# A change to a kernel

A Trainium2 kernel in raw Bass. Each change is traced through the code before it is run; then its result is given, and at the end why.

## The inputs

From the reference program:

~~~python
D_MODEL = 2048
BATCH = 1
SEQ = 256
DEPTH = 1
N_MEM = 256
NORM_EPS = 1e-6
NEG_INF = -1e30
A_HEADS = 12
A_KV_HEADS = 4
A_HEAD_DIM = 64
A_WIDTH = A_HEADS * A_HEAD_DIM
A_KV_WIDTH = A_KV_HEADS * A_HEAD_DIM
WINDOW = 128
BLOCK = 128
ROPE_THETA = 10000.0
R_HEADS = 12
R_HEAD_DIM = 64
R_WIDTH = R_HEADS * R_HEAD_DIM
DECAY_LORA = 64
ICLR_LORA = 64
N_DIR = 2
GN_EPS = 64e-5
R_SHIFT_WIDTH = 3 * R_WIDTH + N_DIR * DECAY_LORA + N_DIR * ICLR_LORA
X_HEADS = 4
X_HEAD_DIM = 128
X_WIDTH = X_HEADS * X_HEAD_DIM
N_BRANCH = 3
IN_WIDTH = (2 * A_WIDTH + 2 * A_KV_WIDTH + R_SHIFT_WIDTH + R_WIDTH
            + 2 * X_WIDTH + N_BRANCH * D_MODEL)
_first_inputs = first_inputs
_narrow_inputs = first_inputs
N_META = 16
POOL_WIDTH = D_MODEL
POOL_WINDOWS = (2, 4, 8, 16)
POOL_GROUPS = len(POOL_WINDOWS)
POOL_GROUP_DIM = POOL_WIDTH // POOL_GROUPS
LRU_WIDTH = D_MODEL
LRU_HEAD_DIM = 256
LRU_HEADS = LRU_WIDTH // LRU_HEAD_DIM
CONV_WIDTH = 4
LRU_C = 8.0
D_FF = 4 * D_MODEL
def setup_inputs(seed=0):
    out = dict(first_inputs(seed))
    for name, value in second_inputs(seed + 1).items():
        if name != "x":
            out[name + "_2"] = value
    for name, value in third_inputs(seed + 2).items():
        if name != "x":
            out[name + "_3"] = value
    return out
def setup_inputs(seed=0):
    import zlib
    import numpy as np
    out = dict(_drawn_inputs(seed))
    spreads = {}
    factors = {'meta_tokens_2': 8.0,
     'norm1_g_2': 8.0,
     'w_in_2': 3.139,
     'pool_w_2': 3.396,
     'pool_scale_2': 8.0,
     'conv_w_2': 64.0,
     'conv_b_2': 64.0,
     'gate_a_w_2': 64.0,
     'gate_a_b_2': 64.0,
     'gate_x_w_2': 64.0,
     'gate_x_b_2': 64.0,
     'lru_lambda_2': 64.0,
     'w_out_2': 3.13,
     'norm2_g_2': 64.0,
     'ln1_b_3': 2.698}
    for name, (base, spread) in spreads.items():
        noise = np.random.default_rng([zlib.crc32(name.encode()), seed]).standard_normal(out[name].shape)
        drawn = base * np.exp(spread * noise) if base else spread * noise
        out[name] = __import__('jax').numpy.asarray(drawn.astype(out[name].dtype))
    for name, factor in factors.items():
        out[name] = (out[name] * factor).astype(out[name].dtype)
    return out
~~~

## The kernel

This version passes the check below. Parts that the changes do not touch are left out, as marked.

~~~python
import numpy as np
import concourse.bass as bass
from concourse import mybir
from contextlib import ExitStack
P = 128
D = 2048
KT = D // P
T = 256
META = 16
TM = META + T
NB = T // P
HALF = KT // 2
UNIT = HALF * P
RING = 4
A_HEADS, A_KV, HD = 12, 4, 64
A_T = A_HEADS * HD // P
KV_T = A_KV * HD // P
R_HEADS = 12
PAIRS = R_HEADS * HD // P
# ... lines 20 to 22 left out
X_HEADS = 4
X_T = X_HEADS
# ... lines 25 to 43 left out
STREAM = [("plain", 14), ("mem_kv", 8), ("attn", 30), ("rwkv", 24), ("merge_a", 40), ("merge_b", 6), ("wout1", 16),
# ... lines 45 to 48 left out
for _name, _n in STREAM:
    FIRST[_name] = N_TILES
    N_TILES += _n
COUNT = dict(STREAM)
# ... lines 53 to 58 stand in the diff
ATTN_TILES = [("shift", k) for k in range(ATTN_BEFORE)] + [x for unit in ATTN_UNITS for x in unit]
BESIDE = 1 + 3
MERGE_A = 10
GO_START, GO_PREP, GO_GRAM, GO_LEVEL, GO_STEP = 8, 24, 3, 1, 1
SHIFT_TILE = 5
# ... lines 64 to 72 left out
PCOL = {}
N_PARAM = 0
for _name, _n in PARAMS:
    PCOL[_name] = N_PARAM
# ... lines 77 to 85 left out
def constants():
# ... lines 87 to 90 left out
    rot = np.zeros((P, P), f)
# ... lines 92 to 97 left out
    half = HD // 2
    inv = np.float32(10000.0) ** (-np.arange(half, dtype=f) / np.float32(half))
    ang = np.arange(T, dtype=f)[None, :] * inv.astype(f)[:, None]
    cos, sin = (np.tile(fn(ang).astype(f), (4, 1)) for fn in (np.cos, np.sin))
# ... lines 102 to 117 left out
class Steps:
    def __init__(self, sem, names):
        self.sem, self.names = sem, list(names)
        self.place = {n: k for k, n in enumerate(self.names)}
        assert len(self.place) == len(self.names), "a step's name stands twice"
        self.cursor = 0
    def at(self, name, it=None):
        n = self.place[name] + 1
        return n if it is None else it * len(self.names) + n
    def done(self, ins, name):
        assert self.names[self.cursor % len(self.names)] == name, (name, self.names[self.cursor % len(self.names)])
        self.cursor += 1
        ins.then_inc(self.sem, 1)
def need(eng, steps, name, it=None):
    eng.wait_ge(steps.sem, steps.at(name, it))
class Tile:
    def __init__(self, first, t, loops=()):
        self.first, self.t, self.loops = first, t, tuple(loops)
    def sum(self, c, m):
        for reg, per in self.loops:
            c = reg * (per * m) + c
        return c
# ... lines 140 to 163 left out
def build(nc, stream, consts, params, w2, a2, wgu, memT, xT, metaT, out):
    F, R = mybir.dt.float32, mybir.dt.float32r
# ... lines 166 to 168 left out
    with ctx:
        def sem(name):
            return ctx.enter_context(nc.semaphore(name))
        K = 1024
# ... lines 173 to 175 left out
        def at(name, offset, shape, dtype=F):
            size = 4 * int(np.prod(shape[1:]))
            assert offset + size <= slab, (name, offset + size - slab)
            return nc.alloc_sbuf_tensor_at(name, list(shape), dtype, offset=base + offset)
        raw = at("raw", 0, [P, RING, HALF, P])
# ... lines 181 to 183 left out
        par = at("par", 62 * K, [P, N_PARAM])
# ... lines 185 to 188 left out
        hw_sb = at("hw_sb", 72 * K + 384, [P, 24])
        RSTD = 72 * K + 512
        B = 74 * K
        banks = [ctx.enter_context(nc.psum_tensor(f"bank{b}", [P, 512], F)) for b in range(8)]
        def const(name):
            return cst[:, CCOL[name]:CCOL[name] + dict(CONSTS)[name]]
        def col(name, k):
            return par[:, PCOL[name]:PCOL[name] + dict(PARAMS)[name]][:, bass.ds(k, 1)]
        raw_in = [sem(f"raw_in{k}") for k in range(RING)]
        hi_ready, lo_ready, units_used = sem("hi_ready"), sem("lo_ready"), sem("units_used")
        def split_hi(act, tile, units=(0, 1)):
            if not tile.loops and tile.first + tile.t >= N_TILES + PAD:
                return
            for k in units:
                slot = (2 * tile.parity + k) % RING
                g = tile.first + tile.t
                act.wait_ge(raw_in[slot], tile.sum(16 * (g // 2 + 1), 8))
                if not tile.start:
                    act.wait_ge(units_used, tile.units(k + 1 - RING))
                nc.scalar.activation(w_hi[:, slot], raw[:, slot], ACT.Copy).then_inc(hi_ready, 1)
# ... lines 209 to 218 left out
        def product(dst, moving, slot, j, kt, first, last, n=T):
# ... lines 220 to 235 left out
        def plain_phase(pe, phase, moving, bank_free, n=T, before=None, entry=None, after=None, peel=1):
            def body(tile):
                if tile.loops or tile.t >= 2:
                    pe.wait_ge(bank_free, tile.local(1, -1))
                elif entry is not None:
                    entry(tile.t)
                first = not tile.loops and tile.t == 0
                full_tile(pe, tile, moving, n, before if first else None)
                hooked(tile, after)
            run_tiles(pe, phase, 2, body, peel=peel)
# ... lines 246 to 251 left out
        class Norm:
            def __init__(self, name, src, n, g, dst, scratch, rstd=RSTD):
# ... lines 254 to 257 left out
                self.hi, self.lo, self.sums, self.stat, self.rooted, self.known = (
                    sem(f"{name}_{b}") for b in ("hi", "lo", "sums", "stat", "rooted", "known"))
            def act_tile(self, act, kt):
                nc.scalar.activation(self.dst[:, kt, 0], self.src[:, kt], ACT.Identity, scale=col(self.g, kt)).then_inc(self.hi, 1)
# ... lines 262 to 267 left out
            def pool_tile(self, pool, kt):
                pool.wait_ge(self.sums, kt * 2 + 1)
                nc.gpsimd.tensor_tensor(self.sq[:], self.src[:, kt], self.src[:, kt], ALU.mult).then_inc(self.sums, 1)
                pool.wait_ge(self.sums, kt * 2 + 2)
                nc.gpsimd.tensor_tensor(self.acc[:], self.acc[:], self.sq[:], ALU.add).then_inc(self.sums, 1)
            def pool(self, pool, src_ready, before=0):
                pool.wait_ge(src_ready, before + 1)
                self.pool_start(pool)
                with pool.Fori(0, KT) as kt:
                    pool.wait_ge(src_ready, kt + (before + 1))
                    self.pool_tile(pool, kt)
            def pe(self, pe):
                pe.wait_ge(self.sums, 2 * KT + 1)
                nc.tensor.matmul(banks[2][:, 0:self.n], const("ones"), self.acc[:], start=True, stop=True).then_inc(self.stat, 1)
            def act_root(self, act):
                act.wait_ge(self.stat, 1)
                nc.scalar.activation(self.std[:], banks[2][:, 0:self.n], ACT.Sqrt, bias=EPS, scale=1.0 / D).then_inc(self.rooted, 1)
            def dve_rstd(self, v):
                v.wait_ge(self.rooted, 1)
                nc.vector.reciprocal(self.rstd[:], self.std[:]).then_inc(self.known, 1)
                v.wait_ge(self.known, 1)
            def ready(self, pe, k):
                pe.wait_ge(self.lo, HALF * (k + 1))
        hx = at("hx", B, [P, KT, 2, T], R)
        sg = at("sg", B + 32 * K, [P, KT, T])
        pl = at("pl", B + 48 * K, [P, 14, T])
        rkv = at("rkv", B + 62 * K, [P, 20, T])
        mkv = at("mkv", B + 82 * K, [P, 8, T])
        Z = B + 90 * K
# ... lines 297 to 299 left out
        x_norm = Norm("x_norm", x_raw, T, "norm_g", hx, B + 122 * K)
        mem_norm = Norm("mem_norm", mem_raw, T, "mem_norm_g", mem_hl, B + 126 * K, B + 129 * K)
        mem_out, plain_out = (sem(n) for n in ("mem_out", "plain_out"))
        def dve_scaled_phase(v, phase, norm, dst, out_sem, hooks=None, late=None, peel=1):
            rstd = norm.rstd[:, norm.n - T:]
            def body(tile):
                hooked(tile, hooks)
                tile_done(v, tile)
                nc.vector.tensor_tensor(dst[:, tile.local()], banks[tile.parity][:, 0:T], rstd, ALU.mult).then_inc(out_sem, 1)
                split_lo(v, tile.later())
                hooked(tile, late)
            run_tiles(v, phase, 2, body, peel=peel)
        def dve_pre_phase(v, phase, norm, tmp, pre_sem, out_sem, hooks=None):
# ... lines 313 to 328 left out
        def act_split_phase(act, phase, hooks=None, peel=1):
            def body(tile):
                split_hi(act, tile.later())
                hooked(tile, hooks)
            run_tiles(act, phase, 2, body, peel=0 if hooks is None else peel)
# ... lines 334 to 336 left out
        pads_zero, shift_copied, shift_step, agate_pre, agate_out = (
            sem(n) for n in ("pads_zero", "shift_copied", "shift_step", "agate_pre", "agate_out"))
# ... lines 339 to 341 left out
        def act_beside(act, tiles):
            for k in tiles:
                tile, kind, m, n = beside(k)
                split_hi(act, tile.later(), (0,))
                if kind == "silu":
                    act.wait_ge(agate_pre, n + 1)
                    nc.scalar.activation(sg[:, m], sa[:, n % 2], ACT.Silu).then_inc(agate_out, 1)
                split_hi(act, tile.later(), (1,))
        def dve_beside(v, tiles):
            for k in tiles:
# ... lines 352 to 354 left out
                if kind == "silu":
                    if n >= 2:
                        v.wait_ge(agate_out, n - 1)
                    nc.vector.tensor_tensor(sa[:, n % 2], psum, x_norm.rstd[:], ALU.mult).then_inc(agate_pre, 1)
# ... lines 359 to 365 left out
                nc.vector.tensor_tensor(p[:, 1:T + 1], psum, x_norm.rstd[:], ALU.mult).then_inc(shift_copied, 1)
                v.wait_ge(shift_copied, n + 1)
                nc.vector.tensor_tensor(s[:], p[:, 0:T], p[:, 2:T + 2], ALU.add).then_inc(shift_step, 1)
                v.wait_ge(shift_step, 3 * n + 1)
                nc.vector.scalar_tensor_tensor(s[:], s[:], 0.5, p[:, 1:T + 1], ALU.mult, ALU.subtract).then_inc(shift_step, 1)
                v.wait_ge(shift_step, 3 * n + 2)
                nc.vector.scalar_tensor_tensor(rkv[:, m], s[:], col("mu", m), p[:, 1:T + 1], ALU.mult, ALU.add).then_inc(shift_step, 1)
                split_lo(v, tile.later())
        def pe_beside(pe, tiles):
            for k in tiles:
                tile = beside(k)[0]
                if k < 2:
                    pe.wait_ge(mem_out, COUNT["mem_kv"] - 1 + k)
                else:
                    _, kind, _, n = beside(k - 2)
                    pe.wait_ge(agate_pre if kind == "silu" else shift_copied, n + 1)
                full_tile(pe, tile, hx)
        def unit_tiles(u):
            first = ATTN_BEFORE + sum(len(x) for x in ATTN_UNITS[:u])
# ... lines 385 to 391 stand in the diff
        sc = [at(f"sc{b}", Z + 4 * K * b, [P, 4, T]) for b in range(2)]
        pr = [at(f"pr{b}", Z + 8 * K + 4 * K * b, [P, 4, T]) for b in range(2)]
        pt = [at(f"pt{b}", Z + 16 * K + 4 * K * b, [P, 4, T]) for b in range(2)]
        mx = at("mx", Z + 24 * K, [P, 10, 4])
# ... lines 396 to 401 left out
        def exp_names(u):
            return [f"ex{u}"] * (u < len(U_ALL)) + [f"sk{u}"] * (u < A_T)
        at_a = Steps(sem("attn_act"), ["sq0"] + [f"std{b}" for b in range(4)] + ["sq1", "std4", "std5", "sq2", "std6", "std7", "vt", "vm0", "vm1"]
# ... lines 405 to 421 stand in the diff
        def sc_bank(u, h):
            return banks[2 + h] if u < A_T else banks[2 + u % 2]
        def pt_bank(u, h):
            return banks[4 + h] if u < A_T else banks[4 + u % 2]
# ... lines 426 to 432 stand in the diff
                tiles = pl[:, 0:8] if k == 0 else pl[:, 8:12]
            else:
                act.wait_ge(mem_out, X_T)
                tiles = mkv[:, 0:X_T]
            at_a.done(nc.scalar.activation(sq_at[:, (0, 8, 12)[k]:(8, 12, 16)[k]], tiles, ACT.Square), f"sq{k}")
        def pe_stats(pe, which):
            for b in which:
                need(pe, at_a, "sq0" if b < 4 else "sq1" if b < 6 else "sq2")
                if b >= 5:
                    need(pe, at_a, f"std{b - 5}")
                at_p.done(nc.tensor.matmul(banks[STAT_BANK[b]][:], const("bdones" if b < 4 else "ones"), sq_at[:, 2 * b:2 * b + 2],
                                           start=True, stop=True), f"stat{b}")
        def act_roots(act, which):
            for b in which:
                need(act, at_p, f"stat{b}")
                dim = HD if b < 4 else P
                at_a.done(nc.scalar.activation(rs_at[:, 2 * b:2 * b + 2], banks[STAT_BANK[b]][:].rearrange("p (a t) -> p a t", a=2),
                                               ACT.Sqrt, bias=EPS, scale=1.0 / dim), f"std{b}")
        def dve_factors(v, which):
            for b in which:
                need(v, at_a, f"std{b}")
                at_v.done(nc.vector.reciprocal(rs_at[:, 2 * b:2 * b + 2], rs_at[:, 2 * b:2 * b + 2]), f"rstd{b}")
        def dve_normed(v, first, last, name):
            need(v, at_v, f"rstd{last // 2 - 1}")
            for k, ((buf, c), g) in list(enumerate(zip(at_src, at_g)))[first:last]:
                ins = nc.vector.scalar_tensor_tensor(buf[:, c], buf[:, c], col(g, 0), rs_at[:, k], ALU.mult, ALU.mult)
# ... lines 459 to 472 stand in the diff
                    need(act, at_p, f"tr{u - 2}")
                for n in range(len(heads(u))):
                    src = sc[u % 2][:, n] if u < A_T else sc_bank(u, 0)[:, T * n:T * n + T]
                    last = nc.scalar.activation(pr[u % 2][:, n], src, ACT.Exp, bias=ngm[:, u, n:n + 1],
                                                scale=1.0 if u < A_T else P ** -0.5, accum_out=sm[:, u, n:n + 1])
                at_a.done(last, f"ex{u}")
                if u < A_T:
# ... lines 480 to 503 stand in the diff
                    last = nc.tensor.transpose(banks[VT_BANK][:, o:o + P], pl[:, 12 + c, b * P:b * P + P], const("ident"))
# ... lines 505 to 517 stand in the diff
                if u >= 2:
                    w = u - 1 if u < A_T or u == A_T else u - 2
                    if w < A_T:
                        need(pe, at_v, f"mask{w}")
# ... lines 522 to 525 left out
                for r, n, b in heads(u):
                    q = pl[r:r + n, u if u < A_T else 8 + u - A_T, b * P:b * P + P]
                    k = pl[r:r + n, A_T + u // 3, :] if u < A_T else mkv[:, u - A_T, :]
                    last = nc.tensor.matmul(sc_bank(u, r // HD)[:, b * T:b * T + T], q, k, start=True, stop=True)
# ... lines 530 to 535 stand in the diff
                    need(pe, at_a, f"pt{u - 1}")
                for n, (r, _, b) in enumerate(heads(u)):
                    for kb in range(NB):
                        o = kb * T + b * P
                        last = nc.tensor.transpose(pt_bank(u, r // HD)[:, o:o + P], pr[u % 2][:, n, kb * P:kb * P + P], const("ident"))
                at_p.done(last, f"tr{u}")
                pe_beside(pe, others[:1])
# ... lines 543 to 548 stand in the diff
                        c = (2 * (u // 3) + h) * HD if u < A_T else (u - A_T) * P
                        v = (vtok if u < A_T else vmtok)[:, kb, c:c + rows]
                        last = nc.tensor.matmul(pv_bank(u)[h * HD:h * HD + rows, 0:T], v, pt[u % 2][:, 2 * h + kb],
                                                start=kb == 0, stop=kb == NB - 1)
# ... lines 553 to 575 stand in the diff
                    need(v, at_p, f"sc{u}")
                    if u >= 2:
                        need(v, at_a, f"ex{u - 2}")
                    mask = const("amask").rearrange("p (b k) -> p b k", b=NB)
# ... lines 580 to 599 left out
            def scale(u):
# ... lines 601 to 612 left out
                first, second, *others = unit_tiles(u)
                dve_beside(v, [first, second])
                need(v, at_p, f"pv{u}")
                v.wait_ge(agate_out, u + 1)
# ... lines 617 to 627 stand in the diff
                scale(u)
        kkn = at("kkn", B + 54 * K, [P, PAIRS, T])
        yall = kkn[:].rearrange("p a (c i) -> p a c i", c=NCH)
        v_bd = at("v_bd", B + 128 * K, [P, NCH, P])
# ... lines 632 to 647 left out
            w["ml"] = v_bd if d == 0 else at("ml1", o + 19 * K, [P, NCH, P])
            for k, n in enumerate(("s", "sx", "ad", "bb", "kd", "e1", "e2", "e3", "th")):
                w[n] = at(f"{n}_{d}", o + 8 * K + K * k, [P, T])
            dirs.append(w)
# ... lines 652 to 695 stand in the diff
            nc.gpsimd.memset(v_bd[:], 0.0).then_inc(zeroed, 1)
            for d in range(2):
                for m in (dirs[d]["abd"], dirs[d]["rbd"], dirs[d]["bbd"], dirs[d]["kbd"]):
                    nc.gpsimd.memset(m[:], 0.0).then_inc(zeroed, 1)
# ... lines 700 to 702 left out
        rw_o = Steps(sem("rwkv_pool"), ["w2t", "a2t", "vbd"] + [f"{n}{d}" for d in D2 for n in ("kbd", "rbd")]
                     + [f"{n}{d}" for d in D2 for n in ("t0_", "t1_", "ml1_")] + [f"{n}{d}" for d in D2 for n in ("u0_", "u1_")]
                     + [f"ml{l}_{d}" for l in LV if l > 1 for d in D2])
        rw_v = Steps(sem("rwkv_dve"), [f"{n}{d}" for d in D2 for n in ("u", "s", "sx")] + [f"{n}{d}" for d in D2 for n in ("ad", "bb", "t", "kd")]
# ... lines 707 to 713 left out
        rw_a = Steps(sem("rwkv_act"), [f"{n}{d}" for d in D2 for n in ("thw", "tha")] + ["vtok0"]
                     + [f"{n}{d}" for d in D2 for n in ("e1", "e2", "e3")] + [f"btok{d}" for d in D2] + [f"ktok{d}" for d in D2]
                     + [f"X{l}_{d}" for l in LV for d in D2] + [f"SA{s}_{d}" for s in ST for d in D2])
        rw_p = Steps(sem("rwkv_pe"), [f"{n}{d}" for d in D2 for n in ("zw", "za")] + ["vtok0"]
# ... lines 718 to 727 left out
        def dve_pair_tile(v, p, j):
# ... lines 729 to 731 left out
            nc.vector.tensor_tensor(dst, banks[tile.parity][:, 0:T], x_norm.rstd[:], ALU.mult).then_inc(gate_kept, 1)
# ... lines 733 to 941 left out
        def pe_rwkv(pe):
            pe.wait_ge(shift_copied, SHIFT_T)
            pe.wait_ge(agate_pre, A_T + X_T)
            with pe.Fori(0, PAIRS) as p:
# ... lines 946 to 950 left out
                def turned(bank, src):
                    for c in range(NCH):
                        last = nc.tensor.transpose(bank[:, P * c:P * c + P], src[:, c], const("ident"))
                    return last
# ... lines 955 to 961 stand in the diff
                    rw_p.done(nc.tensor.matmul(bank_of(d, 0)[:, 0:T], w2t[h], rkv[h, 18], start=True, stop=True), f"zw{d}")
                    rw_p.done(nc.tensor.matmul(bank_of(d, 1)[:, 0:T], a2t[h], rkv[h, 19], start=True, stop=True), f"za{d}")
                need(pe, rw_o, "vbd", p)
# ... lines 965 to 1061 left out
        t2 = at("gn_t2", G0 + 26 * K, [P, PAIRS, T])
        gn_o = Steps(sem("gn_pool"), ["zero"])
        gn_a = Steps(sem("gn_act"), ["gate", "sq", "std"] + [f"hi{q}" for q in range(5)])
        gn_v = Steps(sem("gn_dve"), ["sum", "mean", "center", "var", "rstd", "yn"]
                     + [f"{n}{p}" for p in range(PAIRS) for n in ("ln", "bonus", "sum", "y")]
                     + [f"lo{q}" for q in range(5)])
        gn_p = Steps(sem("gn_pe"), ["bonus0", "bonus1", "bonus2", "y0", "y1", "y2"])
# ... lines 1069 to 1078 left out
        def act_gn(act):
            need(act, rw_v, f"Y{NCH - 1}_1", PAIRS - 1)
            act.wait_ge(gate_kept, BESIDE * PAIRS)
# ... lines 1082 to 1092 left out
            gn_v.done(nc.vector.tensor_reduce(gsum[:], y24, AX.X, ALU.add), "sum")
# ... lines 1094 to 1127 left out
                gn_p.done(nc.tensor.matmul(banks[3 + b][:], const("bdones"), rkv[:, 2 * b:2 * b + 2], start=True, stop=True), f"bonus{b}")
# ... lines 1129 to 1146 left out
        def act_merge(act):
            def body(tile):
# ... lines 1149 to 1152 left out
                if b < N_BRANCH:
# ... lines 1154 to 1157 left out
                    nc.scalar.activation(gt[:, b], gpre[:, b], ACT.Sigmoid,
                                         bias=col("gate_b", rnd(tile, KT * b, 1))).then_inc(gate_out, 1)
# ... lines 1160 to 1176 left out
        def dve_merge(v):
            def body(tile):
# ... lines 1179 to 1182 left out
                if b < N_BRANCH:
                    nc.vector.tensor_tensor(gpre[:, b], banks[tile.parity][:, 0:T], x_norm.rstd[:], ALU.mult).then_inc(gate_pre, 1)
# ... lines 1185 to 1198 left out
        def pe_merge(pe):
            def body(tile):
# ... lines 1201 to 1204 left out
                if b < N_BRANCH:
                    if b < 2 and not tile.loops:
                        pe.wait_ge(gate_kept, BESIDE * PAIRS - 1 + b)
# ... lines 1208 to 1220 left out
        def act_merge_b(act):
            def body(tile):
                act.wait_ge(mg_step, tile.local(5, 5 * MERGE_A - 2))
                for b in range(N_BRANCH):
                    nc.scalar.activation(gt_b[:, b], keep[b][:, tile.local()], ACT.Sigmoid,
                                         bias=col("gate_b", tile.local(1, KT * b + MERGE_A))).then_inc(gate_out, 1)
# ... lines 1227 to 1345 left out
        lru_a = Steps(sem("lru_act"), ["tanh", "exp", "sqrt"])
        lru_v = Steps(sem("lru_dve"), ["one", "scan"])
        lru_o = Steps(sem("lru_pool"), ["ix", "sq", "b", "out"])
# ... lines 1349 to 1387 left out
                lru_o.done(nc.gpsimd.tensor_tensor(mv[:], av[:], av[:], ALU.mult), "sq")
# ... lines 1389 to 1393 left out
        def act_lru(act):
            need_lam(act)
            for tile, g, j, n in own_tiles("lru"):
# ... lines 1397 to 1405 left out
                for o in range(8):
# ... lines 1407 to 1412 left out
                    nc.scalar.activation((gx[g % 2] if ax else ga)[:, k, m], own_bank(tile, o)[:, 0:TM], ACT.Sigmoid,
                                         bias=col("gate_x_b" if ax else "gate_a_b", c)).then_inc(lru_gate, 1)
# ... lines 1415 to 1477 left out
        lam_a = Steps(sem("lam_act"), ["abs", "exp"])
        TERMS = list(range(15, 0, -2))
        lam_v = Steps(sem("lam_dve"), ["two", "inv", "z", "zz", "h15"] + [f"{n}{k}" for k in TERMS[1:] for n in ("m", "h")]
# ... lines 1481 to 1489 left out
        def dve_lam(v):
            e, z, zz, h, t = (lam_sb[:, k] for k in (0, 1, 2, 3, 4))
            def then(ins, name):
                lam_v.done(ins, name)
                need(v, lam_v, name)
            need(v, lam_a, "exp")
            then(nc.vector.tensor_scalar(t, e, 2.0, None, ALU.add), "two")
            then(nc.vector.reciprocal(t, t), "inv")
            then(nc.vector.tensor_tensor(z, e, t, ALU.mult), "z")
            then(nc.vector.tensor_tensor(zz, z, z, ALU.mult), "zz")
            then(nc.vector.tensor_scalar(h, zz, 0.0, 1.0 / TERMS[0], ALU.mult, ALU.add), "h15")
            for k in TERMS[1:]:
                then(nc.vector.tensor_tensor(h, h, zz, ALU.mult), f"m{k}")
                then(nc.vector.tensor_scalar(h, h, 1.0 / k, None, ALU.add), f"h{k}")
            then(nc.vector.scalar_tensor_tensor(h, h, 2.0, z, ALU.mult, ALU.mult), "log")
            then(nc.vector.tensor_scalar(t, par[:, PCOL["lam"]:PCOL["lam"] + KT], -1.0, 0.0, ALU.mult, ALU.max), "neg")
            then(nc.vector.tensor_tensor(t, t, h, ALU.add), "sum")
            then(nc.vector.tensor_scalar(lam_sb[:, 1], t, 8.0, None, ALU.mult), "s8")
            then(nc.vector.tensor_scalar(lam_sb[:, 2], t, -8.0, None, ALU.mult), "n8")
# ... lines 1509 to 1551 left out
        def dve_add_phase(v, phase, dst, scale, out_sem, norm=None):
# ... lines 1553 to 1561 left out
        class Mlp:
# ... lines 1563 to 1600 left out
            def act(self, act, hooks=None, last=None):
                def up(tile, g):
# ... lines 1603 to 1608 left out
                    nc.scalar.activation(self.q[b][:], self.r[b][:], ACT.Square).then_inc(self.sq, 1)
                    act.wait_ge(self.sq, self.nth(tile, 1, g))
# ... lines 1611 to 1619 left out
            def dve(self, v, hooks=None):
                def up(tile, g):
# ... lines 1622 to 1625 left out
                    if not (self.is_group(g, 0) and self.early(tile, g)):
                        v.wait_ge(self.sq, self.nth(tile, -1, g))
# ... lines 1628 to 1646 left out
            def pe(self, pe, before, after=None, entry=None, last=None):
                def up(tile, g):
                    if self.is_group(g, 0) and self.early(tile, g) and entry is not None:
                        entry(tile.t)
                    if not self.early(tile, g):
                        pe.wait_ge(self.relu, self.nth(tile, -1, g))
                    elif not self.is_group(g, 0):
                        pe.wait_ge(self.out, self.nth(tile, -1, g))
                    first = self.is_group(g, 0) and not tile.loops and tile.t == 0
                    full_tile(pe, tile, self.moving, T, before if first else None)
                    if first and after is not None:
                        after()
                def down(tile, g):
                    if self.early(tile, g):
                        pe.wait_ge(self.relu, self.nth(tile, KT - 1, g))
                    else:
                        pe.wait_ge(self.out, self.nth(tile, -1, g))
                    def hidden_ready(k):
                        pe.wait_ge(self.lo, self.nth(tile, HALF * (k + 1) - tile.t, g))
                    full_tile(pe, tile, self.hid, T, hidden_ready if self.early(tile, g) else None)
                    self.last_hooked(tile, g, last)
                self.groups(pe, up, down, SHIFT_TILE // 2 + 2 if last else 1)
# ... lines 1669 to 1763 left out
        g_o = Steps(sem("gla_pool"), ["zero"])
        g_a = Steps(sem("gla_act"), ["csq"] + [f"cstd{b}" for b in range(4)] + [f"idn{h}" for h in H4] + ["abs", "exp", "ln"]
# ... lines 1766 to 1770 left out
        g_v = Steps(sem("gla_dve"), ["crs0", "crs1", "min", "la"] + [f"sum{h}" for h in H4] + ["rest", "crs2", "crs3", "cy", "dec", "qd"]
                    + ["ke", "ki", "clo0", "clo1", "sc0", "sc1"] + state_names(0) + state_names(1) + ["ors0"] + state_names(2) + ["on0", "ors1"]
                    + state_names(3) + ["on1", "oy0", "oy1", "ors2", "on2", "ors3", "olo0", "olo1", "on3", "oy2", "olo2", "oy3", "olo3"])
        g_p = Steps(sem("gla_pe"), [f"cst{b}" for b in range(4)] + [f"z{h}" for h in H4]
# ... lines 1775 to 1789 left out
        def act_gla(act):
# ... lines 1791 to 1844 left out
            after = {1: [conv_roots], 2: [log_sigmoid], 5: [decays], 7: [conv_hi], 9: [keys_by_token],
# ... lines 1846 to 1857 left out
        def dve_gla(v):
# ... lines 1859 to 1930 left out
            after = {1: [lambda: conv_factors([0])], 2: [lambda: conv_factors([1])], 3: [log_sums], 4: [lambda: conv_factors([2])],
# ... lines 1932 to 1949 left out
        def pe_gla(pe):
# ... lines 1951 to 1974 left out
            def values_by_token(which):
                pe.wait_ge(gp_out, 1 + 2 * GLA_H + (4 if which[0] == 0 else GLA_VT))
# ... lines 1977 to 2015 left out
            after = {1: [conv_sums, decay_gates], 9: [keys_by_token], 10: [scores], 13: [lambda: values_by_token((0, 2))],
# ... lines 2017 to 2029 left out
        class LayerNorm:
            def __init__(self, name, x, g, b, dst, scratch):
# ... lines 2032 to 2037 left out
                self.o = Steps(sem(name + "_pool"), ["shifted", "sum", "square", "squares"])
                self.a = Steps(sem(name + "_act"), ["shift", "mu", "std"] + last)
                order = ["musq", "var", "mean", "cen0", "cen1", "rstd", "nrm0", "nrm1", "cen2", "lo0", "nrm2", "lo1", "cen3", "nrm3", "lo2", "lo3"]
                self.v = Steps(sem(name + "_dve"), [n for n in order if dst is not None or not n.startswith("lo")])
                self.p = Steps(sem(name + "_pe"), ["shift", "mean", "var"])
# ... lines 2043 to 2047 left out
            def pool(self, pool, src_ready, before=0):
                pool.wait_ge(src_ready, before + 1)
                for acc in (self.acc, self.acc2):
                    nc.gpsimd.memset(acc[:], 0.0).then_inc(self.quarter, 1)
                with pool.Fori(0, KT // 4) as kt:
                    pool.wait_ge(src_ready, kt + (before + 1))
# ... lines 2054 to 2058 left out
                with pool.Fori(0, KT) as kt:
                    pool.wait_ge(src_ready, kt + (before + 1))
# ... lines 2061 to 2063 left out
                    self.o.done(nc.gpsimd.tensor_tensor(self.acc[:], self.acc[:], self.d[:], ALU.add), "sum")
# ... lines 2065 to 2073 left out
            def pe(self, pe):
                need(pe, self.o, "squares", KT - 1)
                for bank, acc, name in ((2, self.acc, "mean"), (3, self.acc2, "var")):
                    self.p.done(nc.tensor.matmul(banks[bank][:, 0:T], const("ones"), acc[:], start=True, stop=True), name)
# ... lines 2078 to 2124 left out
            def ready(self, pe, k):
                need(pe, self.v, f"lo{2 * k + 1}")
# ... lines 2127 to 2133 left out
        def _(sp):
            for k in range(RING):
                sp.dma_start(raw[:, k], stream[k]).then_inc(raw_in[k], 16)
            rounds = N_UNITS // RING
            by_round = stream[0:RING * rounds].rearrange("(n k) p j c -> n k p j c", k=RING)
            with sp.Fori(1, rounds) as n:
                for k in range(RING):
                    sp.wait_ge(lo_ready, n * RING + (k + 1 - RING))
                    sp.dma_start(raw[:, k], by_round[n, k]).then_inc(raw_in[k], 16)
            for u in range(RING * rounds, N_UNITS):
                sp.wait_ge(lo_ready, u + 1 - RING)
                sp.dma_start(raw[:, u % RING], stream[u]).then_inc(raw_in[u % RING], 16)
# ... lines 2146 to 2169 left out
        def _(act):
            act.dma_start(par[:], params).then_inc(in_par, 16)
# ... lines 2172 to 2186 left out
            act.wait_ge(in_par, 16)
            split_all(x_norm, in_x)
            def after_plain0():
                x_norm.act_root(act)
# ... lines 2191 to 2201 stand in the diff
            act_merge_b(act)
            act.wait_ge(in_meta, 16)
            act_norm_phase(act, "wout1", norm1, wout1_out)
            act_func_phase(act, "gpool", gpl, gpool_pre, PO, ACT.Sigmoid, gpool_out, {0: lambda: norm1.act_root(act)})
# ... lines 2206 to 2218 left out
        def _(v):
# ... lines 2220 to 2222 left out
            for t in range(RING // 2):
                split_lo(v, Tile(0, t))
            v.wait_ge(in_par, 16)
# ... lines 2226 to 2237 stand in the diff
            dve_merge_b(v)
            dve_wout1(v)
            dve_pre_phase(v, "gpool", norm1, gpl, gpool_pre, gpool_out, {0: lambda: norm1.dve_rstd(v)})
            dve_pre_phase(v, "gelu", norm1, gel, gelu_pre, gelu_out)
# ... lines 2242 to 2250 left out
            mlp3.dve(v)
            ln2.dve(v)
        @block.tensor
        def _(pe):
# ... lines 2255 to 2267 stand in the diff
            plain_phase(pe, "wout1", mg, wout1_out, before=lambda k: pe.wait_ge(mg_lo, HALF * (k + 1)),
                        entry=lambda t: pe.wait_ge(gate_pre, N_BRANCH * MERGE_A))
            plain_phase(pe, "gpool", u1, gpool_pre, before=lambda k: norm1.ready(pe, k), after={0: lambda: norm1.pe(pe)},
                        entry=lambda t: pe.wait_ge(wout1_out, KT - 1 + t))
            plain_phase(pe, "gelu", u1, gelu_pre, entry=lambda t: pe.wait_ge(gpool_pre, KT - 1 + t))
            pe_pool(pe)
            pe_lru(pe)
            plain_phase(pe, "glru", u1, glru_pre, entry=lambda t: pe.wait_ge(vl_copied, KT))
            plain_phase(pe, "wout2", mg2, wout2_out, before=lambda k: pe.wait_ge(mg2_lo, HALF * (k + 1)),
                        entry=lambda t: pe.wait_ge(glru_pre, KT - 1 + t))
            mlp2.pe(pe, lambda k: norm2.ready(pe, k), lambda: norm2.pe(pe), lambda t: pe.wait_ge(wout2_out, KT - 1 + t))
            pe_conv3(pe)
            pe_gla(pe)
            plain_phase(pe, "wout3", mix, wout3_out, before=lambda k: need(pe, g_v, ("clo1", "olo3")[k]),
                        entry=lambda t: pe.wait_ge(gp_out, COUNT["gla"] - 1 + t),
                        after={SHIFT_TILE: lambda: ln1.pe_shift(pe)}, peel=SHIFT_TILE // 2 + 2)
            ln1.pe(pe)
            mlp3.pe(pe, lambda k: ln1.ready(pe, k), entry=lambda t: pe.wait_ge(wout3_out, KT - 1 + t),
# ... lines 2286 to 2296 left out
    tiles = {"shift": full_tiles(rs), "silu": full_tiles(np.concatenate([by_pairs(ag), rg, xg], 1))}
# ... lines 2298 to 2365 left out
~~~

## The check

Each version is built for the chip and then run in the instruction-level simulator with its race detector on. The run must end, and the outputs must be finite and agree with the reference within bounds. A version can fail by a data race, a semaphore race, a deadlock, NaN or inf, wrong values, a read of memory that it has not written, or a refusal by the build. The simulator fills memory that was never written with NaN and refuses most reads of bytes that still belong to an earlier tile. The race detector takes semaphore waits and drains, with what follows from them, as order. Queue order serves between TensorE's matmuls and transposes, except in the row-tile case below; on another engine it does not order a compute instruction's write after an earlier compute instruction's read, whatever the distance. It also counts as data races, when nothing orders them, two engines on one PSUM bank and 32-partition quadrant, reads included; two matmuls from different row tiles of one tiling mode into one bank and quadrant; and two Pool instructions in which different Q7 cores both read or both write the same 16 partitions, the cores being counted from each operand's start partition. A wait on an engine's compute instruction covers its earlier compute instructions. Most reads of SBUF or PSUM bytes last written under another tensor's name are refused, padding included.

## Change 1, to the kernel above

~~~diff
--- before.py
+++ after.py
@@ -53,6 +53,7 @@
 PAD = RING // 2
 N_UNITS = 2 * (N_TILES + PAD)
 SHIFT_T = 3 * PAIRS + 2
+ATTN_FIRST = 4
 ATTN_BEFORE = 6
 ATTN_UNITS = [[("silu", u if u < A_T else A_T + PAIRS + u - A_T), ("shift", ATTN_BEFORE + u)]
               + ([("shift", ATTN_BEFORE + A_T + X_T + u)] if ATTN_BEFORE + A_T + X_T + u < SHIFT_T else []) for u in range(A_T + X_T)]
@@ -385,7 +386,7 @@
             return list(range(first, first + len(ATTN_UNITS[u])))
         sq_at = at("sq_at", B + 32 * K, [P, 16, T])
         rs_at = sq_at
-        tmp_at = at("tmp_at", Z, [P, 8, T])
+        rope_tmp = [at(f"rope_tmp{b}", B + (122, 130)[b] * K, [P, 2, T]) for b in range(2)]
         vtok = at("vtok", Z + 32 * K, [P, NB, KV_T * P])
         vmtok = at("vmtok", Z + 34 * K, [P, NB, X_T * P])
         U_ALL = range(A_T + X_T)
@@ -405,17 +406,16 @@
                      + exp_names(0) + [n for u in U_ALL for n in exp_names(u + 1) + [f"pt{u}"]])
         def attn_dve_names():
             names = [f"rstd{b}" for b in range(6)] + ["norm"]
-            names += [f"{s}{b}" for b in range(4) for s in ("sin", "cos", "rope")]
+            names += [f"{s}{b}" for b in range(4) for s in ("sin", "cos", "rope")] + ["rstd6", "rstd7", "xnorm"]
             def soft(u):
                 return [f"{s}{u}" for s in (("mask", "max", "msk", "neg", "dsk") if u < A_T else ("max", "neg"))]
             names += soft(0)
             for u in U_ALL:
                 names += soft(u + 1) if u + 1 < len(U_ALL) else []
                 names += ([f"den{u}"] if u < A_T else []) + [f"rd{u}", f"pr{u}", f"y{u}"]
-                names += [["rstd6"], ["rstd7"], ["xnorm"]][u] if u < 3 else []
             return names
         at_v = Steps(sem("attn_dve"), attn_dve_names())
-        at_p = Steps(sem("attn_pe"), [f"stat{b}" for b in range(8)] + [f"rot{b}" for b in range(4)] + ["vt", "vm0", "vm1"]
+        at_p = Steps(sem("attn_pe"), [f"stat{b}" for b in range(6)] + [f"rot{b}" for b in range(4)] + ["stat6", "stat7", "vt", "vm0", "vm1"]
                      + ["sc0"] + [n for u in U_ALL for n in (f"sc{u + 1}", f"tr{u}", f"pv{u}") if n != f"sc{len(U_ALL)}"])
         def heads(u):
             return [(HD * h, HD, b) for h in range(2) for b in range(NB)] if u < A_T else [(0, P, b) for b in range(NB)]
@@ -426,7 +426,7 @@
         def pv_bank(u):
             return banks[6 + u % 2]
         STAT_BANK = [3, 4, 5, 6, 7, 3, 4, 5]
-        VT_BANK, VM_BANK, ROT_BANK = 5, (6, 5), (2, 3, 7, 4)
+        VT_BANK, VM_BANK, ROT_BANK = 5, (6, 5), (2, 3, 7, 6)
         def act_squares(act, k):
             if k < 2:
                 act.wait_ge(plain_out, (8, 12)[k])
@@ -459,14 +459,14 @@
             at_v.done(ins, name)
         def act_attn(act):
             act.wait_ge(mem_out, COUNT["mem_kv"])
-            act_beside(act, (0, 1))
-            act_beside(act, [2])
+            act_beside(act, [0])
             need(act, at_p, "vt")
             at_a.done(nc.scalar.activation(vtok[:], banks[VT_BANK][:].rearrange("p (b c) -> p b c", b=NB), ACT.Copy), "vt")
             for b in range(NB):
                 need(act, at_p, f"vm{b}")
                 at_a.done(nc.scalar.activation(vmtok[:, b], banks[VM_BANK[b]][:], ACT.Copy), f"vm{b}")
-            act_beside(act, range(3, ATTN_BEFORE))
+                act_beside(act, [1 + b])
+            act_beside(act, range(3, ATTN_FIRST))
             def exps(u):
                 need(act, at_v, f"neg{u}")
                 if u >= 2:
@@ -480,24 +480,30 @@
                     need(act, at_v, f"dsk{u}")
                     at_a.done(nc.scalar.activation(es[:, u], es[:, u], ACT.Exp), f"sk{u}")
             exps(0)
+            act_beside(act, range(ATTN_FIRST, ATTN_BEFORE))
             for u in U_ALL:
                 first, *others = unit_tiles(u)
                 if u + 1 < len(U_ALL):
                     exps(u + 1)
                 act_beside(act, [first])
+                act_kk_root(act, u)
                 need(act, at_p, f"tr{u}")
                 for h in range(2 if u < A_T else 1):
                     last = nc.scalar.activation(pt[u % 2][:, 2 * h:2 * h + 2],
                                                 pt_bank(u, h)[:].rearrange("p (b q) -> p b q", b=NB), ACT.Copy)
                 at_a.done(last, f"pt{u}")
                 act_beside(act, others)
+                if u == A_T - 1:
+                    act_kk_squares(act)
+        def pe_rotated(pe):
+            need(pe, at_v, "norm")
+            for b in range(4):
+                at_p.done(nc.tensor.matmul(banks[ROT_BANK[b]][:], const("rot"), pl[:, 2 * b:2 * b + 2], start=True, stop=True), f"rot{b}")
         def pe_attn(pe):
             pe_beside(pe, [0])
-            need(pe, at_v, "norm")
             need(pe, at_a, "std7")
-            for b in range(4):
-                at_p.done(nc.tensor.matmul(banks[ROT_BANK[b]][:], const("rot"), pl[:, 2 * b:2 * b + 2], start=True, stop=True), f"rot{b}")
-            pe_beside(pe, [1])
+            need(pe, at_v, "rope3")
+            pe.wait_ge(mem_out, COUNT["mem_kv"])
             for b in range(NB):
                 for c in range(KV_T):
                     o = (b * KV_T + c) * P
@@ -505,13 +511,12 @@
             at_p.done(last, "vt")
             for b in range(NB):
                 if b == 1:
-                    pe_beside(pe, [2])
+                    pe_beside(pe, [1])
                     need(pe, at_a, "vt")
                 for c in range(X_T):
                     last = nc.tensor.transpose(banks[VM_BANK[b]][:, c * P:c * P + P], mkv[:, 4 + c, b * P:b * P + P], const("ident"))
                 at_p.done(last, f"vm{b}")
-            pe_beside(pe, range(3, ATTN_BEFORE))
-            need(pe, at_v, "rope3")
+            pe_beside(pe, range(2, ATTN_FIRST))
             def scores(u):
                 if u == A_T:
                     need(pe, at_v, "xnorm")
@@ -530,6 +535,7 @@
                 at_p.done(last, f"sc{u}")
             def values(u):
                 first, *others = unit_tiles(u)
+                pe_kk(pe, u)
                 pe_beside(pe, [first])
                 need(pe, at_v, f"pr{u}")
                 if u >= 1:
@@ -543,6 +549,8 @@
                 need(pe, at_a, f"pt{u}")
                 if u >= 2:
                     need(pe, at_v, f"y{u - 2}")
+                if u in KK_UNITS:
+                    need(pe, kk_a, f"root{KK_UNITS.index(u)}")
                 for h in range(2 if u < A_T else 1):
                     rows = HD if u < A_T else P
                     for kb in range(NB):
@@ -553,23 +561,30 @@
                 at_p.done(last, f"pv{u}")
                 pe_beside(pe, others[1:])
             scores(0)
+            pe_beside(pe, range(ATTN_FIRST, ATTN_BEFORE))
             for u in U_ALL:
                 if u + 1 < len(U_ALL):
                     scores(u + 1)
                 values(u)
-        def dve_attn(v):
-            dve_beside(v, (0, 1))
+        def dve_rope(v, which):
             need(v, at_v, "norm")
-            for b in range(4):
+            for b in which:
                 need(v, at_p, f"rot{b}")
                 cos, sin = (const(n).unsqueeze(1).broadcast_to([P, 2, T]) for n in ("cos", "sin"))
                 two = pl[:, 2 * b:2 * b + 2]
-                t2 = tmp_at[:, 2 * b:2 * b + 2]
+                t2 = rope_tmp[b % 2][:]
+                if b >= 2:
+                    need(v, at_v, f"rope{b - 2}")
                 at_v.done(nc.vector.tensor_tensor(t2, banks[ROT_BANK[b]][:].rearrange("p (a t) -> p a t", a=2), sin, ALU.mult), f"sin{b}")
                 at_v.done(nc.vector.tensor_tensor(two, two, cos, ALU.mult), f"cos{b}")
                 need(v, at_v, f"cos{b}")
                 at_v.done(nc.vector.tensor_tensor(two, two, t2, ALU.add), f"rope{b}")
-            dve_beside(v, range(2, ATTN_BEFORE))
+        def dve_attn(v):
+            dve_beside(v, [0])
+            dve_factors(v, [7])
+            dve_beside(v, [1])
+            dve_normed(v, 8, 16, "xnorm")
+            dve_beside(v, range(2, ATTN_FIRST))
             def soft(u):
                 nb = len(heads(u))
                 if u < A_T:
@@ -617,11 +632,9 @@
                 m = u if u < A_T else 12 + u - A_T
                 at_v.done(nc.vector.tensor_tensor(sg[:, m], pv_bank(u)[:, 0:T], sg[:, m], ALU.mult), f"y{u}")
                 dve_beside(v, others)
-                if u < 2:
-                    dve_factors(v, [6 + u])
-                elif u == 2:
-                    dve_normed(v, 8, 16, "xnorm")
+                dve_kk(v, u)
             soft(0)
+            dve_beside(v, range(ATTN_FIRST, ATTN_BEFORE))
             for u in U_ALL:
                 if u + 1 < len(U_ALL):
                     soft(u + 1)
@@ -652,44 +665,48 @@
         ks = at("ks", B + 82 * K + 17 * K, [P, T])
         keep = [at("gate0", B + 122 * K, [P, PAIRS, T]), at("gate1", B + 48 * K, [P, PAIRS, T]), rkv[:, PAIRS:2 * PAIRS]]
         gate_kept = sem("gate_kept")
-        sq_kk = at("sq_kk", B + 109 * K, [P, PAIRS, T])
-        nrm_kk = at("nrm_kk", B + 90 * K, [P, PAIRS, T])
+        nrm_kk = at("nrm_kk", B + 48 * K, [P, PAIRS, T])
         THIRDS = range(3)
+        KK_UNITS = [A_T + b for b in THIRDS]
         kk_a = Steps(sem("kk_act"), [f"sq{b}" for b in THIRDS] + ["tanh"] + [f"root{b}" for b in THIRDS])
-        kk_v = Steps(sem("kk_dve"), [f"max{b}" for b in THIRDS] + [f"raw{b}" for b in THIRDS] + ["half"] + [f"{n}{b}" for b in THIRDS for n in ("inv", "kk")])
+        kk_v = Steps(sem("kk_dve"), [f"{n}{b}" for b in THIRDS for n in ("max", "inv")] + ["half"] + [f"kk{b}" for b in THIRDS])
         kk_p = Steps(sem("kk_pe"), [f"stat{b}" for b in THIRDS])
         zeroed = sem("rwkv_zeroed")
         def third(ap, b):
             return ap[:, 2 * b:2 * b + 2]
-        def act_kk(act):
-            need(act, at_p, f"pv{A_T + X_T - 1}")
+        def act_kk_squares(act):
+            need(act, at_p, f"sc{A_T - 1}")
+            act.wait_ge(shift_step, 3 * sum(x[0] == "shift" for x in ATTN_TILES[:unit_tiles(A_T)[0]]))
             for b in THIRDS:
                 for p in (2 * b, 2 * b + 1):
-                    last = nc.scalar.activation(sq_kk[:, p], rkv[:, PAIRS + p], ACT.Square, scale=col("k_k", p))
+                    last = nc.scalar.activation(nrm_kk[:, p], rkv[:, PAIRS + p], ACT.Square, scale=col("k_k", p))
                 kk_a.done(last, f"sq{b}")
             kk_a.done(nc.scalar.activation(rkv[:, 18], rkv[:, 18], ACT.Tanh), "tanh")
-            for b in THIRDS:
-                need(act, kk_v, f"max{b}")
-                kk_a.done(nc.scalar.activation(third(nrm_kk, b), third(nrm_kk, b), ACT.Sqrt), f"root{b}")
-        def dve_kk(v):
-            for b in THIRDS:
-                need(v, kk_p, f"stat{b}")
-                kk_v.done(nc.vector.tensor_scalar(third(nrm_kk, b), banks[2 + b][:].rearrange("p (a t) -> p a t", a=2), 1e-24, None,
-                                                  ALU.max), f"max{b}")
-            for b in THIRDS:
-                for p in (2 * b, 2 * b + 1):
-                    last = nc.vector.tensor_scalar(kkn[:, p], rkv[:, PAIRS + p], col("k_k", p), None, ALU.mult)
-                kk_v.done(last, f"raw{b}")
-            kk_v.done(nc.vector.tensor_scalar(hw_sb[:], par[:, PCOL["w0"]:PCOL["w0"] + 24], 0.5, None, ALU.mult), "half")
-            for b in THIRDS:
+        def pe_kk(pe, u):
+            if u in KK_UNITS:
+                b = KK_UNITS.index(u)
+                need(pe, at_v, f"y{u - 2}")
+                need(pe, kk_a, f"sq{b}")
+                kk_p.done(nc.tensor.matmul(pv_bank(u)[:], const("bdones"), third(nrm_kk, b), start=True, stop=True), f"stat{b}")
+        def act_kk_root(act, u):
+            if u in KK_UNITS:
+                b = KK_UNITS.index(u)
+                need(act, kk_p, f"stat{b}")
+                kk_a.done(nc.scalar.activation(third(nrm_kk, b), pv_bank(u)[:].rearrange("p (a t) -> p a t", a=2), ACT.Sqrt), f"root{b}")
+        def dve_kk(v, u):
+            if u in KK_UNITS:
+                b = KK_UNITS.index(u)
                 need(v, kk_a, f"root{b}")
+                kk_v.done(nc.vector.tensor_scalar(third(nrm_kk, b), third(nrm_kk, b), 1e-12, None, ALU.max), f"max{b}")
+                need(v, kk_v, f"max{b}")
                 kk_v.done(nc.vector.reciprocal(third(nrm_kk, b), third(nrm_kk, b)), f"inv{b}")
-                need(v, kk_v, f"inv{b}")
-                kk_v.done(nc.vector.tensor_tensor(third(kkn, b), third(kkn, b), third(nrm_kk, b), ALU.mult), f"kk{b}")
-        def pe_kk(pe):
-            for b in THIRDS:
-                need(pe, kk_a, f"sq{b}")
-                kk_p.done(nc.tensor.matmul(banks[2 + b][:], const("bdones"), third(sq_kk, b), start=True, stop=True), f"stat{b}")
+            elif u == A_T + X_T - 1:
+                kk_v.done(nc.vector.tensor_scalar(hw_sb[:], par[:, PCOL["w0"]:PCOL["w0"] + 24], 0.5, None, ALU.mult), "half")
+                need(v, kk_v, "inv2")
+                for b in THIRDS:
+                    for p in (2 * b, 2 * b + 1):
+                        last = nc.vector.scalar_tensor_tensor(kkn[:, p], rkv[:, PAIRS + p], col("k_k", p), nrm_kk[:, p], ALU.mult, ALU.mult)
+                    kk_v.done(last, f"kk{b}")
         def pool_kk(pool):
             need(pool, at_p, f"pv{A_T + X_T - 1}")
             pool.wait_ge(agate_out, A_T + X_T)
@@ -955,7 +972,7 @@
                 go(GO_START)
                 pe.wait_ge(rw_v.sem, p * len(rw_v.names))
                 need(pe, kk_a, "tanh")
-                need(pe, kk_v, "max2")
+                need(pe, at_v, f"y{A_T + X_T - 1}")
                 for d in D2:
                     need(pe, rw_o, "a2t", p)
                     h = halves()[d]
@@ -2191,11 +2208,10 @@
                 act_lam(act)
                 split_all(mem_norm, in_mem, (0,))
             act_split_phase(act, "plain", {0: after_plain0, 1: lambda: split_all(mem_norm, in_mem, (1,)), 8: lambda: act_squares(act, 0),
-                                           9: lambda: act_roots(act, range(4))}, peel=COUNT["plain"] // 2)
-            act_split_phase(act, "mem_kv", {0: lambda: mem_norm.act_root(act), 1: lambda: act_squares(act, 1), 2: lambda: act_roots(act, (4, 5)),
-                                            5: lambda: act_squares(act, 2), 7: lambda: act_roots(act, (6, 7))}, peel=COUNT["mem_kv"] // 2)
+                                           10: lambda: act_roots(act, range(4)), 12: lambda: act_squares(act, 1)}, peel=COUNT["plain"] // 2)
+            act_split_phase(act, "mem_kv", {0: lambda: (act_roots(act, (4, 5)), mem_norm.act_root(act)), 4: lambda: act_squares(act, 2),
+                                            6: lambda: act_roots(act, (6, 7))}, peel=COUNT["mem_kv"] // 2)
             act_attn(act)
-            act_kk(act)
             act_rwkv(act)
             act_gn(act)
             act_merge(act)
@@ -2226,12 +2242,12 @@
             split_all(x_norm)
             dve_scaled_phase(v, "plain", x_norm, pl, plain_out, {0: lambda: x_norm.dve_rstd(v)},
                              {0: lambda: split_all(mem_norm, (0,)), 1: lambda: split_all(mem_norm, (1,)),
-                              **{10 + b: lambda b=b: dve_factors(v, [b]) for b in range(4)}}, peel=COUNT["plain"] // 2)
-            dve_scaled_phase(v, "mem_kv", mem_norm, mkv, mem_out, {0: lambda: mem_norm.dve_rstd(v)}, {1: lambda: dve_lam(v), 3: lambda: dve_factors(v, [4]),
-                              4: lambda: dve_factors(v, [5]), 5: lambda: dve_normed(v, 0, 8, "norm")},
+                              **{11 + b: lambda b=b: dve_factors(v, [b]) for b in range(3)}}, peel=COUNT["plain"] // 2)
+            dve_scaled_phase(v, "mem_kv", mem_norm, mkv, mem_out, {0: lambda: mem_norm.dve_rstd(v)}, {0: lambda: dve_factors(v, [3]), 1: lambda: dve_factors(v, [4]), 2: lambda: dve_factors(v, [5]),
+                              3: lambda: dve_normed(v, 0, 8, "norm"), 5: lambda: dve_rope(v, (0, 1)), 6: lambda: dve_rope(v, (2, 3)),
+                              7: lambda: dve_factors(v, [6]), 4: lambda: dve_lam(v)},
                              peel=COUNT["mem_kv"] // 2)
             dve_attn(v)
-            dve_kk(v)
             dve_rwkv(v)
             dve_gn(v)
             dve_merge(v)
@@ -2255,13 +2271,11 @@
             def x_stat():
                 pe.wait_ge(in_cst, 16)
                 x_norm.pe(pe)
-            plain_phase(pe, "plain", hx, plain_out, before=lambda k: x_norm.ready(pe, k), after={1: x_stat, 8: lambda: pe_stats(pe, range(4))}, peel=COUNT["plain"] // 2)
-            STATS = {0: lambda: mem_norm.pe(pe), 1: lambda: pe_stats(pe, (4, 5)),
-                     6: lambda: pe_stats(pe, (6, 7))}
+            plain_phase(pe, "plain", hx, plain_out, before=lambda k: x_norm.ready(pe, k), after={1: x_stat, 9: lambda: pe_stats(pe, range(4)), 13: lambda: pe_stats(pe, (4, 5))}, peel=COUNT["plain"] // 2)
+            STATS = {0: lambda: mem_norm.pe(pe), 4: lambda: pe_rotated(pe), 5: lambda: pe_stats(pe, (6, 7))}
             plain_phase(pe, "mem_kv", mem_hl, mem_out, before=lambda k: mem_norm.ready(pe, k), after=STATS, peel=COUNT["mem_kv"] // 2,
                         entry=lambda t: pe.wait_ge(plain_out, COUNT["plain"] - 1 + t))
             pe_attn(pe)
-            pe_kk(pe)
             pe_rwkv(pe)
             pe_merge(pe)
             pe_merge_b(pe)
~~~

### Trace

1. The hunks in order.
   - `ATTN_FIRST = 4`: beside tiles 0-5 split as 0-3 and 4-5.
   - `tmp_at` (Z, 8 KiB) becomes `rope_tmp`, two 2 KiB buffers at B+122K and B+130K.
   - `at_v` and `at_p` name lists reordered; `ROT_BANK` becomes (2, 3, 7, 6).
   - `act_attn`, `pe_attn`, `dve_attn`: rotation and rope leave for the mem_kv phase; beside tiles are regrouped; kk work enters the unit loop.
   - kk block: `sq_kk` goes, `nrm_kk` moves to B+48K, stats use `pv_bank(u)` in units 6-8, and `kkn` is formed after unit 9.
   - `pe_rwkv`: wait on `max2` becomes a wait on `y9`.
   - Hook tables of plain and mem_kv are altered, and the standalone kk calls are removed.

2. Does each `Steps` list match emission?
   - DVE: plain late 11-13 gives rstd0-2. mem_kv late 0-3 gives rstd3, 4, 5, norm. Late 5 and 6 give rope 0-3, and 7 gives rstd6. `dve_attn` gives rstd7, xnorm. That is the list.
   - PE: stat0-3 at plain 9, stat4-5 at 13, rot0-3 at mem_kv 4, stat6-7 at 5, then vt, vm0, vm1. Match.
   - ACT: sq0, std0-3, sq1 in plain; std4-5, sq2, std6-7 in mem_kv. This matches the unchanged `at_a` prefix.
   - kk_v: max0, inv0, max1, inv1, max2, inv2, half, kk0-2. Match. No name assertion fires.

3. Do the plain and mem_kv hooks close a cycle?
   - ACT body t splits tile t+2, which waits for PE to use tile t, and only then runs its hook.
   - ACT hook 8 needs `plain_out` 8, from DVE tile 7. PE after tile 9 needs sq0, whose ACT body needs only PE tile 8. ACT hook 10 needs stat3, which PE issued before tile 10. DVE late 11 needs std0.
   - Last trips: ACT hook 12 waits `plain_out` 12; PE after 13 needs sq1; ACT mem_kv 0 needs stat5, issued before mem_kv tile 0.
   - mem_kv: norm comes after DVE tile 3 and PE waits after tile 4. sq2 waits `mem_out` 4. PE after tile 5 needs sq2, and ACT hook 6 needs stat7. DVE late 5 needs rot1, issued before PE tile 5. Every wait points backwards.

4. PSUM in these phases.
   - stat5 on bank 3 waits std0.
   - rot0 takes bank 2 after the mem_norm statistic. `norm` on DVE follows `dve_rstd`, which waits `rooted`, so ACT's read is over.
   - rot1 on bank 3, rot2 on bank 7 and rot3 on bank 6 follow rstd5, rstd4 and rstd3, all before norm.
   - stat6 on bank 4 and stat7 on bank 5 wait std1 and std2. Bank 4 would have carried rot3 under the old table; the move to bank 6 keeps them apart.
   - vt on bank 5 needs std7. vm0 on bank 6 needs rope3, hence sin3. vm1 on bank 5 needs ACT's vt. Scores on banks 2 and 3 follow rope3.

5. Who owns the bytes of `rope_tmp`?
   - Each is 2·256·4 = 2048 bytes: B+122K..124K and B+130K..132K.
   - mem_norm.rstd, live all through mem_kv, is at B+129K for 1 KiB and ends at B+130K, so it is untouched.
   - x_norm scratch from B+122K was finished in plain: its reciprocal is waited by `known`.
   - vtok is Z+32K = B+122K, the same bytes as `rope_tmp0`. ACT writes vtok after PE's vt, which needs rope3, after rope2's read. Ordered.
   - Reuse: b = 2 and 3 wait rope0 and rope1. The addition waits cos, which covers sin.
   - The addresses of p, s and sa and the slab size are left out; the printed lines show no overlap.

6. In-place data: cos writes `pl` after rot's read, by `need(v, at_p, f"rot{b}")`. `xnorm` waits rstd7, which covers DVE's own writes of mkv and the factors. sg row 0, over rs_at, is first written by ACT in unit 0 after `agate_pre`, later than xnorm. PE reads mkv 4-7 for vm after `mem_out` 8. All are ordered.

7. Opening of attention.
   - PE: tile 0, vt, vm0, tile 1, vm1, tiles 2-3, sc0, tiles 4-5. ACT: split body 0, vt, vm0, body 1, vm1, bodies 2-3, exps(0), bodies 4-5. DVE: 0, rstd7, 1, xnorm, 2-3, soft(0), 4-5.
   - PE tile 2 needs hi from ACT body 0 and lo from DVE body 0. Tile 4 needs bodies 2. ACT body 1 needs PE tile 1, which sits before the wait on vt's copy and needs `mem_out` 8 and lo from DVE's mem_kv body 7. exps(0) needs neg0, from sc0, before tile 4. No cycle.

8. kk squares.
   - Units 0-3 hold 3 tiles, others 2, so unit 6 starts at index 6+12+4 = 22. Before it are 6+6+4 = 16 shift tiles: wait value 48, with three increments per tile. They cover keys 6-11 (unit 5 gives 11) and row 18 (unit 2).
   - `nrm_kk` is B+48K..54K, i.e. pl rows 0-5, the queries. `need(act, at_p, "sc5")` puts the write after the last query read. Keys at rows 6-7 survive for nothing more, and cross queries 8-11 lie beyond 54K.
   - DVE reaches shift 16 before `pv5`; PE's tile 21 comes after tr5, before any wait on the squares. No cycle.

9. Unit 6, first trip of kk: PE waits y4 (bank 6 free) and sq0, then issues stat0. ACT's root0 reads bank 6 into nrm_kk rows 0-1 after PE's read of them. PE's pv6 waits root0. DVE waits root0, then max, then inv. Unit 7 uses bank 7 with y5, unit 8 bank 6 with y6. The 1e-12 floor after the square root equals the 1e-24 floor before it.

10. `kkn` at B+54K..60K is over pl rows 6-11. DVE writes it in unit 9 after pv9, so sc9's reads are done. It reads nrm_kk after `need(v, kk_v, "inv2")`. The operands are SBUF with a per-partition scalar column, legal on VectorE.

11. Removed waits: PE's first use of banks 2-7 in rwkv waits y9. That follows pv9, pt9, ex9 and y8, so banks 2-7 are clear. tanh is still waited. Pool keeps `pv9` and `agate_out`.

12. Does gate1, also at B+48K, overwrite nrm_kk while DVE still reads it? Both are DVE work, and the Trainium skill says same-engine hazards can need a semaphore. The order rests on a wait covering kk2 before that gate tile. kkn's own DVE consumer needs such a wait, but those lines are left out. Nothing printed shows a fault.

13. Weighing: names, counts, banks and overlaps close on printed lines. The riskiest new access is ACT's square into pl's query rows, closed by `need(act, at_p, f"sc{A_T - 1}")`. The gate1 reuse and the unseen scratch addresses leave some doubt. The forecast is a pass.

Verdict before the run: it passes the check (chance of passing: 80 in 100).

### Result

The version passed the check.

## Why change 1 passed

A near version failed with a data race:

~~~text
RaceCondition: Single-core race (core 0)
READ(mkv_63) without proper synchronization with prior op WRITE(mkv_63) which is DVE instruction #152, but this READ is only synchronized with DVE instructions through #151.
Prior Instruction I-4555 : DVE TensorTensor wait:S[units_used]>=44 out=[dt.float32@mkv_63_set+1792:[[2048, 128], [1, 256]]] in=[dt.float32@bank1_set:[[512, 128], [1, 256]], dt.float32@mem_norm_rstd_74_set:[[256, 128], [1, 256]]] op=AluOpType.mult  update:S[mem_out]++1
[cut]
~~~

From that version to this one (the hunks that bear on the fault; 4 others are left out):

~~~diff
--- before.py
+++ after.py
@@ -504,4 +504,5 @@
             need(pe, at_a, "std7")
             need(pe, at_v, "rope3")
+            pe.wait_ge(mem_out, COUNT["mem_kv"])
             for b in range(NB):
                 for c in range(KV_T):
~~~

The weakest place is the start of `pe_attn`. The transposes into `VM_BANK` read `mkv[:, 4 + c, ...]`, tiles 4 to 7, and those of `vm0` now stand before `pe_beside(pe, [1])`, whose wait is `mem_out` 8.

Before `vm0`, beside tile 0 waits only for `mem_out` 7. `need(pe, at_v, "rope3")` reaches only DVE's late hook 6, and DVE writes tile 7 after that hook. `std7` rests on squares of tiles 0 to 3. None of these covers tile 7. The added `pe.wait_ge(mem_out, COUNT["mem_kv"])` waits for 8 and does.

The near version lacked that line. Its message names the write at `mkv_63_set+1792`, which is 7·256, tile 7, with `S[mem_out]++1`. It is DVE #152, and the read is ordered only through #151. The reader is not named; likely it is the `vm0` transpose with c = 3, and #151 is likely `rope3`. Before the change, `pe_beside(pe, [1])` stood ahead of these transposes and supplied the wait.

The deciding rule comes from the check: a wait on an engine's compute instruction covers its earlier compute instructions, not a later one. The near version differs in 4 other hunks that are not printed; of the printed lines, only this wait differs, and it bears on the pair in the message.

The trace in hindsight. The forecast was right. Step 6 decided it: "PE reads mkv 4-7 for vm after `mem_out` 8". It did not say that `rope3` and the tile 0 wait stop one DVE tile short, which is why that line is indispensable.

Recounted: 16 shift tiles give 48, unit 6 starts at index 22, rstd ends at B+130K where `rope_tmp1` begins, and stat5 follows std0 on bank 3.

Step 12 rested on left-out lines for the reuse of B+48K by gate1, and step 5 for the addresses of p, s and sa. The pass settles both for the simulator only; on a chip they are not run.

To carry over. When a transpose or matmul is moved ahead of a block that carried its wait, recount which producer tile each remaining wait covers; a wait on a hook between two tiles does not cover the tile written after it.
